# A change to a kernel

A Trainium2 kernel in raw Bass. Each change is traced through the code before it is run; then its result is given, and at the end why.

## The inputs

From the reference program:

~~~python
D_MODEL = 1024
BATCH = 1
SEQ = 1024
DEPTH = 1
CHUNK = 64
PLE_DIM = 256
EPS = 1e-6
SSM_WIDTH = D_MODEL // 2
SSM_GROUP = 16
SSM_GROUPS = SSM_WIDTH // SSM_GROUP
SSM_STATE = 64
DT_MIN = 1e-3
DT_MAX = 1e-1
N_HEADS = 8
HEAD_DIM = 64
ATTN_WIDTH = N_HEADS * HEAD_DIM
IDX_HEADS = 8
IDX_DIM = 32
TOPK_MAX = 256
Q_BLOCK = 128
ROPE_THETA = 10000.0
IN_SIZES = (SSM_WIDTH, ATTN_WIDTH, ATTN_WIDTH, ATTN_WIDTH, IDX_HEADS * IDX_DIM, IDX_DIM, IDX_HEADS, D_MODEL, D_MODEL)
IN_COLS = sum(IN_SIZES)
N_EXPERTS = 32
TOP_K = 4
D_FF = D_MODEL
SWIGLU_LIMIT = 7.0
SWIGLU_ALPHA = 1.702
kernel_name = 'hybrid_s5_dsa_moe_ple_block'
~~~

The reference program's inputs, by name, type and shape:

~~~text
x: float32 [1, 1024, 1024]
p: float32 [1, 1, 1024, 256]
w_in: float32 [1, 1024, 4392]
b_gates: float32 [1, 2048]
lam_re: float32 [1, 32, 64]
lam_im: float32 [1, 32, 64]
log_dt: float32 [1, 32]
b_re: float32 [1, 32, 64, 16]
b_im: float32 [1, 32, 64, 16]
c_re: float32 [1, 32, 16, 64]
c_im: float32 [1, 32, 16, 64]
d_skip: float32 [1, 32, 16]
w_glu: float32 [1, 512, 512]
b_glu: float32 [1, 512]
w_ssm_br: float32 [1, 512, 1024]
w_attn_br: float32 [1, 512, 1024]
w_o: float32 [1, 1024, 1024]
norm_mix: float32 [1, 1024]
norm_ffn: float32 [1, 1024]
w_router: float32 [1, 1024, 32]
b_router: float32 [1, 32]
w_gate: float32 [1, 32, 1024, 1024]
b_gate: float32 [1, 32, 1024]
w_up: float32 [1, 32, 1024, 1024]
b_up: float32 [1, 32, 1024]
w_down: float32 [1, 32, 1024, 1024]
b_down: float32 [1, 32, 1024]
w_ple_gate: float32 [1, 1024, 1024]
w_ple_proj: float32 [1, 256, 1024]
norm_final: float32 [1024]
~~~

## The kernel

This version passes the check below. Parts that the changes do not touch are left out, as marked.

~~~python
# ... lines 1 to 5 stand in the diff
F32 = mybir.dt.float32
BF16 = mybir.dt.bfloat16
U32 = mybir.dt.uint32
I32 = mybir.dt.int32
ALU = mybir.AluOpType
ACT = mybir.ActivationFunctionType
AX = mybir.AxisListType
P = 128
D = 1024
SEQ = 1024
EPS = 1e-6
KC = D // P
TT = SEQ // P
HALF = 512
GROUPS, GCH, STATE = 32, 16, 64
SSM = GROUPS * GCH
PAIRS = GROUPS // 2
STEP = P // GCH
CHUNKS = SEQ // STEP
HEADS, HD = 8, 64
AW = HEADS * HD
IH, ID = 8, 32
TOPK = 256
PLE = 256
EXPERTS, TOP = 32, 4
# ... lines 31 to 52 left out
class Order:
    def __init__(self, eng, sem):
        self.eng, self.sem, self.n, self.said = eng, sem, 0, {}
    def go(self, ins):
        self.n += 1
        return ins.then_inc(self.sem, 1)
    def wait(self):
        self.eng.wait_ge(self.sem, self.n)
    def then(self, ins):
        self.go(ins)
        self.wait()
    def tell(self, ins, sem):
        self.said[sem.name] = self.said.get(sem.name, 0) + 1
        ins.then_inc(sem, 1)
        self.eng.wait_ge(sem, self.said[sem.name])
def norm_and_ssm(nc, I, S, hT, y2T, psb, const):
    ctx, sems = ExitStack(), []
    with ctx:
        sb = lambda n, s, d=F32: ctx.enter_context(nc.sbuf_tensor("a_" + n, s, d))
        sem = lambda n: own_sem(nc, sems, "a_" + n)
        x_all = sb("x_all", [P, TT, D])
        flat = x_all[:, :, :].rearrange("p a b -> p (a b)")
# ... lines 75 to 102 left out
        x_in, w_in_, par_in = [sem(f"x_in{i}") for i in range(TT)], sem("w_in"), sem("par_in")
# ... lines 104 to 114 left out
        sq_done, inner_done, sig_done, gel_done = sem("sq_done"), sem("inner_done"), sem("sig_done"), sem("gel_done")
# ... lines 116 to 118 left out
        ident = const["ident"]
# ... lines 120 to 216 left out
        def _(dve):
# ... lines 218 to 223 left out
            def wide(a, like):
                for _ in range(len(like.shape) - len(a.shape)):
                    a = a.unsqueeze(len(a.shape))
                return a.broadcast_to(list(like.shape))
# ... lines 228 to 311 left out
            for n in range(8):
                i, b = n // 4, n % 4
                src = psb[6 + i][:, b * P:(b + 1) * P].rearrange("p (j g h) -> p g j h", g=2, h=GCH)
# ... lines 315 to 480 left out
def attention(nc, I, S, hT, y2T, oT, psb, const):
    ctx, sems = ExitStack(), []
    with ctx:
        sb = lambda n, s, d=F32: ctx.enter_context(nc.sbuf_tensor("b_" + n, s, d))
        sem = lambda n: own_sem(nc, sems, "b_" + n)
# ... lines 486 to 499 left out
        turn = sb("turn", [P, 2, AW // 2])
# ... lines 501 to 504 left out
        ident = const["ident"]
        w_in_ = [sem(f"w_in{s}") for s in range(3)]
# ... lines 507 to 515 left out
        N_QK = 2 * TT
# ... lines 517 to 575 left out
        def _(act):
            for t, name in ((cos, "t_cos"), (sin, "t_sin")):
                act.dma_start(t[:, :, :], I[name].rearrange("(t p) n -> p t n", p=P)).then_inc(rope_in, 16)
            for t in range(TT):
                cols = slice(t * P, (t + 1) * P)
                src = psb[4 + t % 4][:, :].rearrange("p (b n) -> p b n", b=4)
# ... lines 582 to 603 left out
            for t in range(TT):
                act.wait_ge(proj_ready, N_QK + t + 1)
                src = psb[(N_QK + t) % 4][:, :].rearrange("p (j two d) -> p j two d", two=2, d=HD)
# ... lines 607 to 705 left out
        def _(pe):
            mm = nc.tensor.matmul
# ... lines 708 to 814 left out
class Pass:
    def __init__(self, nc, sems, psb, att, tiles, depth):
        self.heads = [(i, h) for i in tiles for h in range(HEADS)]
        self.n, self.depth, self.psb, self.att = len(self.heads), depth, psb, att
        self.width = 2 * SEQ // depth
        sem = lambda n: own_sem(nc, sems, f"b{depth}_{n}")
        self.s_ready, self.m_done, self.e_done, self.pt_ready = sem("s_ready"), sem("m_done"), sem("e_done"), sem("pt_ready")
# ... lines 822 to 834 left out
    def turned(self, n):
        return (self.psb[2], self.psb[3]) if self.depth == 2 else (self.psb[2 + n % 2],)
NT = 208
WIDTHS = (128, 136, 144, 160, NT)
# ... lines 839 to 841 left out
REC = 4
NO_ROW = SEQ * TOP
def rsqrt(v, o, out, a, t):
    o.then(v.tensor_scalar(t.bitcast(I32), a.bitcast(I32), 1, None, ALU.logical_shift_right))
    o.then(v.tensor_scalar(out.bitcast(I32), t.bitcast(I32), -1.0, float(0x5F3759DF), ALU.mult, ALU.add))
    for _ in range(4):
        o.then(v.scalar_tensor_tensor(t, out, 1.0, out, ALU.mult, ALU.mult))
# ... lines 849 to 855 stand in the diff
        sem = lambda n: own_sem(nc, sems, "c_" + n)
        w_ab = sb("w_ab", [P, 4, D])
        w_o = sb("w_o", [P, KC, D])
        gate = sb("gate", [P, 2, HALF])
# ... lines 860 to 862 left out
        h2 = sb("h2", [P, 2, D])
        h2T = sb("h2T", [P, 2, KC, P])
        gain = sb("gain", [P, D])
        w_r = sb("w_r", [P, KC, EXPERTS])
# ... lines 867 to 895 stand in the diff
        gm_in = [sem(f"gm_in{s}") for s in range(2)]
        x_in = [sem(f"x_in{s}") for s in range(2)]
        br_ready, mix_done = sem("br_ready"), sem("mix_done")
# ... lines 899 to 908 stand in the diff
        def _(sp):
            sp.dma_start(w_ab[:, :, :], I["w_attn_br"][0].rearrange("(k p) n -> p k n", p=P)).then_inc(w_in_, 16)
            for m in range(2 * KC):
# ... lines 912 to 914 left out
                cols = slice(t * HALF, (t + 1) * HALF)
                sp.dma_start(gate[:, m % 2, :], S["gate_a"][b, :, cols]).then_inc(gm_in[m % 2], 16)
                sp.dma_start(mix_s[:, m % 2, :], S["mix_s"][b, :, cols]).then_inc(gm_in[m % 2], 16)
                if m == 1:
                    sp.dma_start(w_o[:, :, :], I["w_o"][0].rearrange("(k p) n -> p k n", p=P)).then_inc(wo_in, 16)
            for i in range(TT + 1):
# ... lines 921 to 924 left out
                if i >= 1:
                    rows = slice((i - 1) * P, i * P)
# ... lines 927 to 961 stand in the diff
            with nc.allow_non_contiguous_dma(reason="small rows, repeated over partitions"):
                act.dma_start(gain[:, :], I["norm_ffn"][0].unsqueeze(0).broadcast_to([P, D])).then_inc(par_in, 16)
                act.dma_start(b_r[:, :], I["b_router"][0].unsqueeze(0).broadcast_to([P, EXPERTS])).then_inc(par_in, 16)
                act.dma_start(w_r[:, :, :], I["w_router"][0].rearrange("(k p) e -> p k e", p=P)).then_inc(par_in, 16)
                act.dma_start(tri[:, :], I["t_tri"]).then_inc(par_in, 16)
# ... lines 967 to 972 left out
            for i in range(TT):
                act.wait_ge(r1_done, i + 1)
                if i:
                    act.wait_ge(sq_done, i)
                nc.scalar.activation(sq[:, :], r1[:, i % 2, :], ACT.Square, accum_out=ssq[:, 0, i:i + 1]).then_inc(sq_done, 1)
# ... lines 978 to 991 stand in the diff
                b, t = m // 2, m % 2
                to = mixT[:, b, t * HALF:(t + 1) * HALF]
                dve.wait_ge(br_ready, m + 1)
                dve.wait_ge(gm_in[m % 2], 32 * (m // 2 + 1))
                o.then(v.tensor_tensor(to, psb[m % 4][:, :], gate[:, m % 2, :], ALU.mult))
                o.tell(v.tensor_tensor(to, to, mix_s[:, m % 2, :], ALU.add), mix_done)
            for i in range(TT + 1):
                if i < TT:
                    dve.wait_ge(x_in[i % 2], 16 * (i // 2 + 1))
                    dve.wait_ge(o_ready, i + 1)
                    if i >= 2:
                        dve.wait_ge(r1_out[i % 2], 32 * (i // 2))
                    half = lambda b: (r1[:, i % 2, b * HALF:(b + 1) * HALF], psb[2 * (i % 2) + b][:, :], x_t[:, i % 2, b * HALF:(b + 1) * HALF])
                    o.then(v.tensor_tensor(*half(0), ALU.add))
                    o.tell(v.tensor_tensor(*half(1), ALU.add), r1_done)
                    dve.wait_ge(sq_done, i + 1)
                    one = lambda r: ssq[:, r, i:i + 1]
                    o.then(v.tensor_scalar(one(0), one(0), 1.0 / D, EPS, ALU.mult, ALU.add))
                    rsqrt(v, o, one(1), one(0), one(2))
                    o.tell(v.scalar_tensor_tensor(h2[:, i % 2, :], r1[:, i % 2, :], one(1), gain[:, :], ALU.mult, ALU.mult), h2_done)
# ... lines 1012 to 1077 stand in the diff
            pe.wait_ge(b_in, 48)
            for j in range(6):
                last = nc.tensor.transpose(psb[4 + j // 2][:, (j % 2) * P:(j % 2 + 1) * P], b_nat[:, j, :], ident)
            last.then_inc(bt_ready, 1)
            pe.wait_ge(w_in_, 16)
            for m in range(2 * KC):
# ... lines 1084 to 1088 left out
                last.then_inc(br_ready, 1)
# ... lines 1090 to 1092 left out
            for i in range(TT + 2):
# ... lines 1094 to 1108 left out
                if i >= 2:
                    n = i - 2
                    pe.wait_ge(ht_used, 2 * n + 2)
                    if n >= 2:
                        pe.wait_ge(lg_done, n - 1)
# ... lines 1114 to 1130 stand in the diff
        sem = lambda n: own_sem(nc, sems, "d_" + n)
        w_g, w_u, w_d = (sb(n, [P, NCW, KC, CW]) for n in ("w_g", "w_u", "w_d"))
        x_rows, x_rows2 = sb("x_rows", [P, D]), sb("x_rows2", [NT2, D])
        xT = sb("xT", [P, KC, NT])
        aT = sb("aT", [P, KC, NT])
        yT = sb("yT", [P, 2, NT])
        y_rows, y_rows2 = sb("y_rows", [P, D]), sb("y_rows2", [NT2, D])
        g_sb, s_sb, u_sb = sb("g_sb", [P, 2, NT]), sb("s_sb", [P, 2, NT]), sb("u_sb", [P, 2, NT])
        nxt, nxt2 = sb("nxt", [P, REC]), sb("nxt2", [NT2, REC])
# ... lines 1140 to 1146 stand in the diff
        rows_clear = sem("rows_clear")
        sp_held, pool_held = sem("sp_held"), sem("pool_held")
        cur_ready, gu_ready, g_done, gu_read, s_done, a_done = (sem(n) for n in ("cur_ready", "gu_ready", "g_done", "gu_read", "s_done", "a_done"))
        xt_ready, xt_used, yd_ready, yt_done, yr_ready, yr_done = (sem(n) for n in ("xt_ready", "xt_used", "yd_ready", "yt_done", "yr_ready", "yr_done"))
        block = ctx.enter_context(nc.Block())
        def held(eng, own):
            eng.sem_inc(own, 1)
# ... lines 1154 to 1162 left out
        def _(sp):
# ... lines 1164 to 1168 left out
            def body(w, first):
# ... lines 1170 to 1172 left out
                sp.dma_start(b_nxt[:, :, :], bias_all[:, bass.ds(e, 1), :, :].rearrange("p a j b -> p (a j) b")).then_inc(b_in, 16)
# ... lines 1174 to 1179 left out
                for c in range(NCW):
                    if not first:
# ... lines 1182 to 1188 stand in the diff
                pool.dma_start(nxt[:, :], S["list"][bass.ds(w * NT, P), :]).then_inc(list_in, 16)
                pool.dma_start(nxt2[:, :], S["list"][bass.ds(w * NT + P, NT2), :]).then_inc(list_in, 16)
                pool.wait_ge(list_in, 32 * (w + 1))
                held(pool, pool_held)
                for t, n, s in ((x_rows, nxt, x_in), (x_rows2, nxt2, x2_in)):
                    nc.gpsimd.indirect_dma_start(out=t[:, :], out_offset=None, in_=S["h2"],
                                                 in_offset=bass.IndirectOffsetOnAxis(ap=n[:, 0:1].bitcast(U32), axis=0),
                                                 bounds_check=SEQ - 1, oob_is_err=False).then_inc(s, 16)
            def body(w, first):
# ... lines 1198 to 1202 left out
                for t, n in ((y_rows, cur), (y_rows2, cur2)):
                    nc.gpsimd.indirect_dma_start(out=S["ys"], out_offset=bass.IndirectOffsetOnAxis(ap=n[:, 1:2].bitcast(U32), axis=0),
                                                 in_=t[:, :], in_offset=None, bounds_check=NO_ROW - 1, oob_is_err=False).then_inc(y_out, 16)
                pool.wait_ge(y_out, 32 * (w + 1))
# ... lines 1207 to 1212 stand in the diff
        @block.scalar
        def _(act):
            def turned_rows(w):
                for r, (k0, k1) in enumerate(XR):
                    act.wait_ge(xt_ready, len(XR) * w + r + 1)
                    nc.scalar.copy(xT[:, k0:k1, :], psb[XB[r]][:, 0:(k1 - k0) * NT].rearrange("p (k n) -> p k n", n=NT)).then_inc(xt_used, 1)
            def body(w, first):
                for b in range(KC):
                    act.wait_ge(g_done, KC * w + b + 1)
# ... lines 1222 to 1225 left out
                    nc.scalar.activation(s_sb[:, b % 2, :], g_sb[:, b % 2, :], ACT.Sigmoid, scale=1.702).then_inc(s_done, 1)
                turned_rows(w + 1)
                for b in range(KC + 1):
# ... lines 1229 to 1234 left out
                    if b >= 2 and b % 2 == 0:
                        r = b // 2 - 1
                        act.wait_ge(yr_ready, 4 * w + r + 1)
                        src = psb[5 + r % 2]
# ... lines 1239 to 1244 stand in the diff
        def _(dve):
            v = nc.vector
            def body(w, first):
# ... lines 1248 to 1256 left out
                for b in range(KC + 1):
                    if b < KC:
                        src, s = psb[b % 3], b % 2
# ... lines 1260 to 1262 left out
                        v.tensor_scalar(g_sb[:, s, :], src[:, 0:NT], b_cur[:, 0, b:b + 1], SWIGLU_LIMIT, ALU.add, ALU.min).then_inc(g_done, 1)
                        v.tensor_scalar(u_sb[:, s, :], src[:, CW:CW + NT], b_cur[:, 1, b:b + 1], SWIGLU_LIMIT, ALU.add, ALU.min).then_inc(gu_read, 1)
                        dve.wait_ge(gu_read, KC * w + b + 1)
                        v.tensor_scalar(u_sb[:, s, :], u_sb[:, s, :], -SWIGLU_LIMIT, 1.0, ALU.max, ALU.add).then_inc(dve_step, 1)
                    if b >= 1:
                        s = (b - 1) % 2
                        dve.wait_ge(s_done, KC * w + b)
# ... lines 1270 to 1275 stand in the diff
            mm, tr = nc.tensor.matmul, nc.tensor.transpose
            def turn_rows(w):
                pe.wait_ge(x_in, 16 * (w + 1))
                pe.wait_ge(x2_in, 16 * (w + 1))
                if not isinstance(w, int):
                    pe.wait_ge(yr_done, 4 * (w - 1))
                for r, (k0, k1) in enumerate(XR):
                    for k in range(k0, k1):
                        at = (k - k0) * NT
                        tr(psb[XB[r]][:, at:at + P], x_rows[:, k * P:(k + 1) * P], ident)
                        last = tr(psb[XB[r]][:, at + P:at + NT], x_rows2[:, k * P:(k + 1) * P], ident[0:NT2, 0:NT2])
                    last.then_inc(xt_ready, 1)
# ... lines 1288 to 1326 left out
            def body(w, first):
                width = pe.snap(width_reg, min_val=0, max_val=len(WIDTHS) - 1)
                for n, wd in enumerate(WIDTHS):
# ... lines 1330 to 1337 stand in the diff
    ctx, sems = ExitStack(), []
# ... lines 1339 to 1355 stand in the diff
        res = sb("res", [P, 2, D])
        ident = const["ident"]
        w_in_, gain_in = sem("w_in"), sem("gain_in")
# ... lines 1359 to 1366 stand in the diff
            def load(i):
# ... lines 1368 to 1377 stand in the diff
                sp.wait_ge(res_done, i + 1)
                if i + NB < TT:
                    load(i + NB)
                sp.dma_start(out[0, i * P:(i + 1) * P, :], res[:, i % 2, :]).then_inc(outs[i % 2], 16)
            for s in range(2):
                sp.wait_ge(outs[s], 16 * (TT // 2))
# ... lines 1384 to 1398 stand in the diff
                nc.scalar.activation(sq[:, :], r[:, i % NB, :], ACT.Square, accum_out=ssq[:, 0, i:i + 1]).then_inc(sq_done, 1)
        @block.vector
        def _(dve):
            v = nc.vector
            o = Order(dve, dve_step)
            def gather_sum(i):
                s = i % NB
                dve.wait_ge(t_in[s], 48 * (i // NB + 1))
# ... lines 1407 to 1409 left out
                o.wait()
# ... lines 1411 to 1413 left out
            for i in range(TT):
                s = i % 2
                if i + 1 < TT:
                    gather_sum(i + 1)
# ... lines 1418 to 1425 stand in the diff
                o.then(v.tensor_scalar(one(0), one(0), 1.0 / D, EPS, ALU.mult, ALU.add))
                rsqrt(v, o, one(1), one(0), one(2))
# ... lines 1428 to 1431 left out
        def _(pe):
            mm = nc.tensor.matmul
# ... lines 1434 to 1465 stand in the diff
    with ctx:
        sb = lambda n, s, d=F32: ctx.enter_context(nc.sbuf_tensor(n, s, d))
        dram = lambda n, s, d=F32: nc.dram_tensor("s_" + n, s, d, kind="Internal").ap()
# ... lines 1469 to 1488 stand in the diff
        'w_down', 'b_down', 'w_ple_gate', 'w_ple_proj', 'norm_final']
# ... lines 1490 to 1497 left out
def kernel(**inputs):
# ... lines 1499 to 1504 left out
    ins = {n: nc.dram_tensor(n, a.shape, _mybir.dt.from_np(a.dtype), kind="ExternalInput").ap() for n, a in arrays.items()}
# ... lines 1506 to 1509 left out
~~~

## The check

Each version is built for the chip and then run in the instruction-level simulator with its race detector on. The run must end, and the outputs must be finite and agree with the reference within bounds. A version can fail by a data race, a semaphore race, a deadlock, NaN or inf, wrong values, a read of memory that it has not written, or a refusal by the build. The simulator fills memory that was never written with NaN and refuses most reads of bytes that still belong to an earlier tile.

## Change 1, to the kernel above

~~~diff
--- before.py
+++ after.py
@@ -1,5 +1,6 @@
 import math
 from contextlib import ExitStack
+from types import SimpleNamespace
 import numpy as np
 import concourse.bass as bass
 from concourse import mybir
@@ -849,7 +850,35 @@
         o.then(v.tensor_tensor(t, t, a, ALU.mult))
         o.then(v.tensor_scalar(t, t, -0.5, 1.5, ALU.mult, ALU.add))
         o.then(v.tensor_tensor(out, out, t, ALU.mult))
-def mix_and_route(nc, I, S, oT, mixT, items_sb, class_sb, bias_all, psb, const):
+def route_buffers(space):
+    flat = space.rearrange("p b t -> p (b t)")
+    used = 0
+    def sb(n, shape, dtype=F32):
+        nonlocal used
+        size = math.prod(shape[1:])
+        words = size // 2 if dtype == BF16 else size
+        part = flat[:, used:used + words]
+        used += words
+        if dtype != F32:
+            part = part.bitcast(dtype)
+        names = "abcd"[:len(shape) - 1]
+        return part.rearrange(f"p ({' '.join(names)}) -> p {' '.join(names)}", **dict(zip(names, shape[1:])))
+    R = SimpleNamespace()
+    R.logits = sb("logits", [P, TT, EXPERTS])
+    R.tri16, R.ones16 = sb("tri16", [P, P], BF16), sb("ones16", [P, P], BF16)
+    R.iota_e, R.iota_w = sb("iota_e", [P, EXPERTS]), sb("iota_w", [P, 1])
+    R.rec = sb("rec", [P, TT, TOP, REC])
+    R.v8, R.i8 = sb("v8", [P, TT, 8]), sb("i8", [P, TT, 8], U32)
+    R.i4f = sb("i4f", [P, TT, TOP])
+    R.wts, R.wsum = sb("wts", [P, TT, TOP]), sb("wsum", [P, 2, TT])
+    R.hot = sb("hot", [P, TOP, TT, EXPERTS])
+    R.hsum, R.hsum16 = sb("hsum", [P, TT, EXPERTS]), sb("hsum16", [P, TT, EXPERTS], BF16)
+    R.place, R.picked = sb("place", [P, TT, EXPERTS]), sb("picked", [P, TT, EXPERTS])
+    R.cnt = sb("cnt", [P, 9, EXPERTS])
+    R.slot_f, R.slot_u = sb("slot_f", [P, TOP, TT]), sb("slot_u", [P, TOP, TT], U32)
+    R.item_e, R.cls, R.item_i = sb("item_e", [P, 1]), sb("cls", [P, 1]), sb("item_i", [P, 2], I32)
+    return R
+def mix_and_route(nc, I, S, oT, mixT, R, bias_all, psb, const):
     ctx, sems = ExitStack(), []
     with ctx:
         sb = lambda n, s, d=F32: ctx.enter_context(nc.sbuf_tensor("c_" + n, s, d))
@@ -867,29 +896,10 @@
         b_r = sb("b_r", [P, EXPERTS])
         sq = sb("sq", [P, D])
         ssq = sb("ssq", [P, 4, TT])
-        logits = sb("logits", [P, TT, EXPERTS])
-        v8 = sb("v8", [P, TT, 8])
-        i8 = sb("i8", [P, TT, 8], U32)
-        i4f = sb("i4f", [P, TT, TOP])
-        wts = sb("wts", [P, TT, TOP])
-        wsum = sb("wsum", [P, 2, TT])
-        iota_e = sb("iota_e", [P, EXPERTS])
-        iota_w = sb("iota_w", [P, 1])
-        hot = sb("hot", [P, TOP, TT, EXPERTS])
-        hsum = sb("hsum", [P, TT, EXPERTS])
-        hsum16 = sb("hsum16", [P, TT, EXPERTS], BF16)
         tri = sb("tri", [P, P])
-        tri16, ones16 = sb("tri16", [P, P], BF16), sb("ones16", [P, P], BF16)
-        place = sb("place", [P, TT, EXPERTS])
-        picked = sb("picked", [P, TT, EXPERTS])
-        cnt = sb("cnt", [P, 9, EXPERTS])
-        slot_f = sb("slot_f", [P, TOP, TT])
-        slot_u = sb("slot_u", [P, TOP, TT], U32)
-        rec = sb("rec", [P, TT, TOP, REC])
         empty = sb("empty", [P, LIST // P, REC])
-        item_e, cls = sb("item_e", [P, 1]), sb("cls", [P, 1])
-        item_i = sb("item_i", [P, 2], I32)
         b_nat = sb("b_nat", [P, 6, P])
+        logits, tri16, ones16, rec = R.logits, R.tri16, R.ones16, R.rec
         ident = const["ident"]
         dve_step, act_step = sem("dve_step"), sem("act_step")
         w_in_, wo_in, par_in = sem("w_in"), sem("wo_in"), sem("par_in")
@@ -899,10 +909,7 @@
         o_ready, r1_done, sq_done, h2_done = sem("o_ready"), sem("r1_done"), sem("sq_done"), sem("h2_done")
         r1_out = [sem(f"r1_out{s}") for s in range(2)]
         ht_ready, ht_used, lg_ready, lg_done = sem("ht_ready"), sem("ht_used"), sem("lg_ready"), sem("lg_done")
-        sh_done, e_done = sem("sh_done"), sem("e_done")
-        hs_done, pos_ready, slots_done, items_done = sem("hs_done"), sem("pos_ready"), sem("slots_done"), sem("items_done")
-        list_clear, pool_step, pool_const, list_out, item_out, item_back, w_out = (
-            sem(n) for n in ("list_clear", "pool_step", "pool_const", "list_out", "item_out", "item_back", "w_out"))
+        list_clear, pool_step = sem("list_clear"), sem("pool_step")
         b_in, bt_ready = sem("b_in"), sem("bt_ready")
         block = ctx.enter_context(nc.Block())
         @block.sync
@@ -927,35 +934,23 @@
                     sp.wait_ge(h2_done, i)
                     sp.dma_start(S["r1"][rows, :], r1[:, (i - 1) % 2, :]).then_inc(r1_out[(i - 1) % 2], 16)
                     sp.dma_start(S["h2"][rows, :], h2[:, (i - 1) % 2, :]).then_inc(r1_out[(i - 1) % 2], 16)
-            sp.wait_ge(items_done, 1)
-            with nc.allow_non_contiguous_dma(reason="512 bytes"):
-                sp.dma_start(S["items"].rearrange("c n -> n c"), item_i[:, :]).then_inc(item_out, 16)
-            sp.wait_ge(item_out, 16)
-            sp.dma_start(class_sb[:, :], S["items"][1:2, :]).then_inc(item_back, 16)
             for s in range(2):
                 sp.wait_ge(r1_out[s], 16 * TT)
-            sp.wait_ge(item_back, 16)
         @block.gpsimd
         def _(pool):
             g = nc.gpsimd
-            g.iota(iota_e[:, :], pattern=[[1, EXPERTS]], base=0, channel_multiplier=0, allow_small_or_imprecise_dtypes=True).then_inc(pool_const, 1)
-            g.iota(iota_w[:, :], pattern=[[1, 1]], base=0, channel_multiplier=1, allow_small_or_imprecise_dtypes=True).then_inc(pool_const, 1)
+            pool.wait_ge(br_ready, 2 * KC)
+            g.iota(R.iota_e[:, :], pattern=[[1, EXPERTS]], base=0, channel_multiplier=0, allow_small_or_imprecise_dtypes=True).then_inc(pool_step, 1)
+            g.iota(R.iota_w[:, :], pattern=[[1, 1]], base=0, channel_multiplier=1, allow_small_or_imprecise_dtypes=True).then_inc(pool_step, 1)
             g.memset(empty[:, :, :], 0.0).then_inc(pool_step, 1)
-            pool.wait_ge(pool_step, 1)
+            pool.wait_ge(pool_step, 3)
             g.iota(empty[:, :, 0:2].bitcast(U32), pattern=[[0, LIST // P], [0, 2]], base=NO_ROW, channel_multiplier=0).then_inc(pool_step, 1)
             g.memset(rec[:, :, :, :], 0.0).then_inc(pool_step, 1)
-            pool.wait_ge(pool_step, 3)
+            pool.wait_ge(pool_step, 5)
             pool.dma_start(S["list"].rearrange("(p n) r -> p n r", p=P), empty[:, :, :]).then_inc(list_clear, 16)
             g.iota(rec[:, :, :, 0].bitcast(U32), pattern=[[P, TT], [0, TOP]], base=0, channel_multiplier=1).then_inc(pool_step, 1)
             g.iota(rec[:, :, :, 1].bitcast(U32), pattern=[[P * TOP, TT], [1, TOP]], base=0, channel_multiplier=TOP).then_inc(pool_step, 1)
-            pool.wait_ge(pool_step, 5)
             pool.wait_ge(list_clear, 16)
-            pool.wait_ge(slots_done, 1)
-            for k in range(TOP):
-                for i in range(TT):
-                    g.indirect_dma_start(out=S["list"], out_offset=bass.IndirectOffsetOnAxis(ap=slot_u[:, k, i:i + 1], axis=0),
-                                         in_=rec[:, i, k, :], in_offset=None).then_inc(list_out, 16)
-            pool.wait_ge(list_out, 16 * TOP * TT)
         @block.scalar
         def _(act):
             o = Order(act, act_step)
@@ -978,14 +973,12 @@
                 for b in range(2):
                     act.wait_ge(ht_ready, 2 * i + b + 1)
                     nc.scalar.copy(h2T[:, i % 2, 4 * b:4 * b + 4, :], psb[4 + b][:, :].rearrange("p (b n) -> p b n", b=4)).then_inc(ht_used, 1)
-            act.wait_ge(sh_done, 1)
-            nc.scalar.activation(wts[:, :, :], wts[:, :, :], ACT.Exp).then_inc(e_done, 1)
-            o.wait()
         @block.vector
         def _(dve):
             v = nc.vector
             o = Order(dve, dve_step)
             dve.wait_ge(par_in, 64)
+            dve.wait_ge(br_ready, 2 * KC)
             o.go(v.tensor_copy(tri16[:, :], tri[:, :]))
             o.go(v.memset(ones16[:, :], 1.0))
             for m in range(2 * KC):
@@ -1012,66 +1005,6 @@
                 if i >= 1:
                     dve.wait_ge(lg_ready, i)
                     o.tell(v.tensor_tensor(logits[:, i - 1, :], psb[6 + (i - 1) % 2][:, 0:EXPERTS], b_r[:, :], ALU.add), lg_done)
-            for i in range(TT):
-                o.go(v.max(v8[:, i, :], logits[:, i, :]))
-            o.wait()
-            for i in range(TT):
-                o.go(v.max_index(i8[:, i, :], v8[:, i, :], logits[:, i, :]))
-            o.tell(v.tensor_tensor(wts[:, :, :], v8[:, :, 0:TOP], v8[:, :, 0:1].broadcast_to([P, TT, TOP]), ALU.subtract), sh_done)
-            o.wait()
-            o.then(v.tensor_copy(i4f[:, :, :], i8[:, :, 0:TOP]))
-            dve.wait_ge(pool_const, 2)
-            shape = [P, TT, EXPERTS]
-            for k in range(TOP):
-                o.go(v.tensor_tensor(hot[:, k], iota_e[:, :].unsqueeze(1).broadcast_to(shape), i4f[:, :, k:k + 1].broadcast_to(shape), ALU.is_equal))
-            o.wait()
-            o.go(v.tensor_tensor(hsum[:, :, :], hot[:, 0], hot[:, 1], ALU.add))
-            o.then(v.tensor_tensor(picked[:, :, :], hot[:, 2], hot[:, 3], ALU.add))
-            o.tell(v.tensor_tensor(hsum16[:, :, :], hsum[:, :, :], picked[:, :, :], ALU.add), hs_done)
-            dve.wait_ge(e_done, 1)
-            o.then(v.tensor_reduce(wsum[:, 0, :], wts[:, :, :], AX.X, ALU.add))
-            o.then(v.reciprocal(wsum[:, 1, :], wsum[:, 0, :]))
-            dve.wait_ge(pool_step, 5)
-            o.then(v.tensor_tensor(rec[:, :, :, 2], wts[:, :, :], wsum[:, 1, :].unsqueeze(2).broadcast_to([P, TT, TOP]), ALU.mult))
-            dve.wait_ge(pos_ready, 1)
-            COUNT, ITEMS_OF, ONE, END, FIRST, CLASS, SHARE, REST, EDGE = range(9)
-            c = lambda n: cnt[:, n, :]
-            wide = lambda n: c(n).unsqueeze(1).broadcast_to(shape)
-            o.then(v.tensor_copy(c(COUNT), psb[1][:, 0:EXPERTS]))
-            o.then(v.tensor_scalar(c(ITEMS_OF), c(COUNT), 0.0, None, ALU.is_gt))
-            for n in range(1, -(-SEQ // NT)):
-                o.then(v.scalar_tensor_tensor(c(ITEMS_OF), c(COUNT), float(n * NT), c(ITEMS_OF), ALU.is_gt, ALU.add))
-            o.then(v.memset(c(ONE), 1.0))
-            o.then(v.tensor_tensor_scan(c(END), c(ONE), c(ITEMS_OF), 0.0, ALU.mult, ALU.add))
-            o.then(v.tensor_tensor(c(FIRST), c(END), c(ITEMS_OF), ALU.subtract))
-            o.then(v.tensor_scalar(c(FIRST), c(FIRST), float(NT), None, ALU.mult))
-            o.go(v.memset(c(CLASS), 0.0))
-            o.then(v.memset(c(SHARE), float(WIDTHS[0])))
-            for n in range(len(WIDTHS) - 1):
-                o.then(v.scalar_tensor_tensor(c(EDGE), c(ITEMS_OF), float(WIDTHS[n]), c(COUNT), ALU.mult, ALU.is_lt))
-                o.go(v.tensor_tensor(c(CLASS), c(CLASS), c(EDGE), ALU.add))
-                o.then(v.scalar_tensor_tensor(c(SHARE), c(EDGE), float(WIDTHS[n + 1] - WIDTHS[n]), c(SHARE), ALU.mult, ALU.add))
-            o.then(v.tensor_scalar(c(REST), c(SHARE), -1.0, float(NT), ALU.mult, ALU.add))
-            number = psb[0][:, 0:TT * EXPERTS].rearrange("p (t e) -> p t e", t=TT)
-            o.then(v.tensor_tensor(place[:, :, :], number, wide(FIRST), ALU.add))
-            for n in range(1, -(-SEQ // NT)):
-                o.then(v.tensor_scalar(c(EDGE), c(SHARE), float(n), None, ALU.mult))
-                o.then(v.tensor_tensor(picked[:, :, :], number, wide(EDGE), ALU.is_ge))
-                o.then(v.tensor_tensor(picked[:, :, :], picked[:, :, :], wide(REST), ALU.mult))
-                o.then(v.tensor_tensor(place[:, :, :], place[:, :, :], picked[:, :, :], ALU.add))
-            for k in range(TOP):
-                o.then(v.tensor_tensor(picked[:, :, :], hot[:, k], place[:, :, :], ALU.mult))
-                o.then(v.tensor_reduce(slot_f[:, k, :], picked[:, :, :], AX.X, ALU.add))
-            o.tell(v.tensor_copy(slot_u[:, :, :], slot_f[:, :, :]), slots_done)
-            o.then(v.tensor_scalar(c(EDGE), c(END), iota_w[:, 0:1], None, ALU.is_le))
-            o.then(v.tensor_reduce(item_e[:, :], c(EDGE), AX.X, ALU.add))
-            o.then(v.tensor_scalar(item_e[:, :], item_e[:, :], float(EXPERTS - 1), None, ALU.min))
-            o.then(v.tensor_scalar(c(EDGE), iota_e[:, :], item_e[:, 0:1], None, ALU.is_equal))
-            o.then(v.tensor_tensor(c(EDGE), c(EDGE), c(CLASS), ALU.mult))
-            o.then(v.tensor_reduce(cls[:, :], c(EDGE), AX.X, ALU.add))
-            o.then(v.tensor_copy(items_sb[:, 0:1], c(END)[0:1, EXPERTS - 1:EXPERTS]))
-            o.then(v.tensor_copy(item_i[:, 1:2], cls[:, :]))
-            o.tell(v.tensor_copy(item_i[:, 0:1], item_e[:, :]), items_done)
         @block.tensor
         def _(pe):
             mm = nc.tensor.matmul
@@ -1114,17 +1047,10 @@
                     for k in range(KC):
                         last = mm(psb[6 + n % 2][:, 0:EXPERTS], h2T[:, n % 2, k, :], w_r[:, k, :], start=k == 0, stop=k == KC - 1)
                     last.then_inc(lg_ready, 1)
-            pe.wait_ge(hs_done, 1)
-            for i in range(TT):
-                for j in range(i + 1):
-                    mm(psb[0][:, i * EXPERTS:(i + 1) * EXPERTS], (tri16 if j == i else ones16)[:, :], hsum16[:, j, :], start=j == 0, stop=j == i)
-            for j in range(TT):
-                last = mm(psb[1][:, 0:EXPERTS], ones16[:, :], hsum16[:, j, :], start=j == 0, stop=j == TT - 1)
-            last.then_inc(pos_ready, 1)
     clear_sems(nc, sems)
 CW = 256
 NCW = D // CW
-def experts(nc, I, S, items_sb, class_sb, bias_all, psb, const):
+def experts(nc, I, S, R, items_sb, class_sb, bias_all, psb, const):
     ctx, sems = ExitStack(), []
     with ctx:
         sb = lambda n, s, d=F32: ctx.enter_context(nc.sbuf_tensor("d_" + n, s, d))
@@ -1140,7 +1066,17 @@
         cur, cur2 = sb("cur", [P, REC]), sb("cur2", [NT2, REC])
         b_nxt, b_cur = sb("b_nxt", [P, 3, KC]), sb("b_cur", [P, 3, KC])
         e_sb = sb("e_sb", [1, 1], I32)
+        PK = PLE // P
+        w_proj = sb("w_proj", [P, PK, D])
+        p_all = sb("p_all", [P, TT, PLE])
+        pT = sb("pT", [P, 2, PK, P])
+        pp = sb("pp", [P, 2, D])
         ident = const["ident"]
+        sh_done, e_done, routed = sem("sh_done"), sem("e_done"), sem("routed")
+        hs_done, pos_ready, slots_done, items_done = sem("hs_done"), sem("pos_ready"), sem("slots_done"), sem("items_done")
+        list_out, item_out, item_back = sem("list_out"), sem("item_out"), sem("item_back")
+        ple_in, p_ready, pt_done, pp_ready, pp_done = (sem(n) for n in ("ple_in", "p_ready", "pt_done", "pp_ready", "pp_done"))
+        pp_out = [sem(f"pp_out{s}") for s in range(2)]
         wg_in, wu_in, wd_in = ([sem(f"{n}{c}") for c in range(NCW)] for n in ("wg_in", "wu_in", "wd_in"))
         e_in, b_in, list_in, x_in, x2_in, y_out = (sem(n) for n in ("e_in", "b_in", "list_in", "x_in", "x2_in", "y_out"))
         dve_step = sem("dve_step")
@@ -1182,7 +1118,18 @@
                         sp.wait_ge(yd_ready, KC * w - KC + 2 * c + 2)
                     sp.dma_start(w_d[:, c], I["w_down"][0][bass.ds(e, 1), :, c * CW:(c + 1) * CW]
                                  .rearrange("a (k p) n -> p (a k) n", p=P)).then_inc(wd_in[c], 16)
+            sp.dma_start(p_all[:, :, :], I["p"][0, 0].rearrange("(t p) n -> p t n", p=P)).then_inc(ple_in, 16)
+            sp.dma_start(w_proj[:, :, :], I["w_ple_proj"][0].rearrange("(k p) n -> p k n", p=P)).then_inc(ple_in, 16)
+            sp.wait_ge(items_done, 1)
+            with nc.allow_non_contiguous_dma(reason="512 bytes"):
+                sp.dma_start(S["items"].rearrange("c n -> n c"), R.item_i[:, :]).then_inc(item_out, 16)
+            sp.wait_ge(item_out, 16)
+            sp.dma_start(class_sb[:, :], S["items"][1:2, :]).then_inc(item_back, 16)
+            sp.wait_ge(item_back, 16)
+            held(sp, sp_held)
             loop(sp, body)
+            for s in range(2):
+                sp.wait_ge(pp_out[s], 16 * (TT // 2))
         @block.gpsimd
         def _(pool):
             def fetch(w):
@@ -1207,6 +1154,13 @@
             nc.gpsimd.memset(x_rows[:, :], 0.0).then_inc(rows_clear, 1)
             nc.gpsimd.memset(x_rows2[:, :], 0.0).then_inc(rows_clear, 1)
             pool.wait_ge(rows_clear, 2)
+            pool.wait_ge(slots_done, 1)
+            for k in range(TOP):
+                for i in range(TT):
+                    nc.gpsimd.indirect_dma_start(out=S["list"], out_offset=bass.IndirectOffsetOnAxis(ap=R.slot_u[:, k, i:i + 1], axis=0),
+                                         in_=R.rec[:, i, k, :], in_offset=None).then_inc(list_out, 16)
+            pool.wait_ge(list_out, 16 * TOP * TT)
+            pool.wait_ge(items_done, 1)
             fetch(0)
             loop(pool, body)
             pool.wait_ge(list_in, 32)
@@ -1239,6 +1193,19 @@
                         cols = slice(r * 2 * P, (r + 1) * 2 * P)
                         nc.scalar.activation(y_rows[:, cols], src[:, 0:2 * P], ACT.Copy, scale=cur[:, 2:3])
                         nc.scalar.activation(y_rows2[:, cols], src[0:NT2, 2 * P:4 * P], ACT.Copy, scale=cur2[:, 2:3]).then_inc(yr_done, 1)
+            act.wait_ge(sh_done, 1)
+            nc.scalar.activation(R.wts[:, :, :], R.wts[:, :, :], ACT.Exp).then_inc(e_done, 1)
+            for i in range(TT):
+                act.wait_ge(p_ready, i + 1)
+                nc.scalar.copy(pT[:, i % 2], psb[2 + i % 2][:, 0:PLE].rearrange("p (b n) -> p b n", b=PK)).then_inc(pt_done, 1)
+                if i >= 2:
+                    act.wait_ge(pp_out[i % 2], 16 * (i // 2))
+                for b in range(2):
+                    act.wait_ge(pp_ready, 2 * i + b + 1)
+                    nc.scalar.copy(pp[:, i % 2, b * HALF:(b + 1) * HALF], psb[4 + b][:, :]).then_inc(pp_done, 1)
+                act.wait_ge(pp_done, 2 * i + 2)
+                act.dma_start(S["pp"][i * P:(i + 1) * P, :], pp[:, i % 2, :]).then_inc(pp_out[i % 2], 16)
+            act.wait_ge(items_done, 1)
             turned_rows(0)
             loop(act, body)
         @block.vector
@@ -1270,6 +1237,65 @@
                         v.tensor_tensor(s_sb[:, s, :], s_sb[:, s, :], g_sb[:, s, :], ALU.mult).then_inc(dve_step, 1)
                         dve.wait_ge(dve_step, 2 * KC * w + min(b + 1, KC) + b)
                         v.tensor_tensor(aT[:, b - 1, :], s_sb[:, s, :], u_sb[:, s, :], ALU.mult).then_inc(a_done, 1)
+            o = Order(dve, routed)
+            for i in range(TT):
+                o.go(v.max(R.v8[:, i, :], R.logits[:, i, :]))
+            o.wait()
+            for i in range(TT):
+                o.go(v.max_index(R.i8[:, i, :], R.v8[:, i, :], R.logits[:, i, :]))
+            o.tell(v.tensor_tensor(R.wts[:, :, :], R.v8[:, :, 0:TOP], R.v8[:, :, 0:1].broadcast_to([P, TT, TOP]), ALU.subtract), sh_done)
+            o.wait()
+            o.then(v.tensor_copy(R.i4f[:, :, :], R.i8[:, :, 0:TOP]))
+            shape = [P, TT, EXPERTS]
+            for k in range(TOP):
+                o.go(v.tensor_tensor(R.hot[:, k], R.iota_e[:, :].unsqueeze(1).broadcast_to(shape), R.i4f[:, :, k:k + 1].broadcast_to(shape), ALU.is_equal))
+            o.wait()
+            o.go(v.tensor_tensor(R.hsum[:, :, :], R.hot[:, 0], R.hot[:, 1], ALU.add))
+            o.then(v.tensor_tensor(R.picked[:, :, :], R.hot[:, 2], R.hot[:, 3], ALU.add))
+            o.tell(v.tensor_tensor(R.hsum16[:, :, :], R.hsum[:, :, :], R.picked[:, :, :], ALU.add), hs_done)
+            dve.wait_ge(e_done, 1)
+            o.then(v.tensor_reduce(R.wsum[:, 0, :], R.wts[:, :, :], AX.X, ALU.add))
+            o.then(v.reciprocal(R.wsum[:, 1, :], R.wsum[:, 0, :]))
+            o.then(v.tensor_tensor(R.rec[:, :, :, 2], R.wts[:, :, :], R.wsum[:, 1, :].unsqueeze(2).broadcast_to([P, TT, TOP]), ALU.mult))
+            dve.wait_ge(pos_ready, 1)
+            COUNT, ITEMS_OF, ONE, END, FIRST, CLASS, SHARE, REST, EDGE = range(9)
+            c = lambda n: R.cnt[:, n, :]
+            wide = lambda n: c(n).unsqueeze(1).broadcast_to(shape)
+            o.then(v.tensor_copy(c(COUNT), psb[1][:, 0:EXPERTS]))
+            o.then(v.tensor_scalar(c(ITEMS_OF), c(COUNT), 0.0, None, ALU.is_gt))
+            for n in range(1, -(-SEQ // NT)):
+                o.then(v.scalar_tensor_tensor(c(ITEMS_OF), c(COUNT), float(n * NT), c(ITEMS_OF), ALU.is_gt, ALU.add))
+            o.then(v.memset(c(ONE), 1.0))
+            o.then(v.tensor_tensor_scan(c(END), c(ONE), c(ITEMS_OF), 0.0, ALU.mult, ALU.add))
+            o.then(v.tensor_tensor(c(FIRST), c(END), c(ITEMS_OF), ALU.subtract))
+            o.then(v.tensor_scalar(c(FIRST), c(FIRST), float(NT), None, ALU.mult))
+            o.go(v.memset(c(CLASS), 0.0))
+            o.then(v.memset(c(SHARE), float(WIDTHS[0])))
+            for n in range(len(WIDTHS) - 1):
+                o.then(v.scalar_tensor_tensor(c(EDGE), c(ITEMS_OF), float(WIDTHS[n]), c(COUNT), ALU.mult, ALU.is_lt))
+                o.go(v.tensor_tensor(c(CLASS), c(CLASS), c(EDGE), ALU.add))
+                o.then(v.scalar_tensor_tensor(c(SHARE), c(EDGE), float(WIDTHS[n + 1] - WIDTHS[n]), c(SHARE), ALU.mult, ALU.add))
+            o.then(v.tensor_scalar(c(REST), c(SHARE), -1.0, float(NT), ALU.mult, ALU.add))
+            number = psb[0][:, 0:TT * EXPERTS].rearrange("p (t e) -> p t e", t=TT)
+            o.then(v.tensor_tensor(R.place[:, :, :], number, wide(FIRST), ALU.add))
+            for n in range(1, -(-SEQ // NT)):
+                o.then(v.tensor_scalar(c(EDGE), c(SHARE), float(n), None, ALU.mult))
+                o.then(v.tensor_tensor(R.picked[:, :, :], number, wide(EDGE), ALU.is_ge))
+                o.then(v.tensor_tensor(R.picked[:, :, :], R.picked[:, :, :], wide(REST), ALU.mult))
+                o.then(v.tensor_tensor(R.place[:, :, :], R.place[:, :, :], R.picked[:, :, :], ALU.add))
+            for k in range(TOP):
+                o.then(v.tensor_tensor(R.picked[:, :, :], R.hot[:, k], R.place[:, :, :], ALU.mult))
+                o.then(v.tensor_reduce(R.slot_f[:, k, :], R.picked[:, :, :], AX.X, ALU.add))
+            o.tell(v.tensor_copy(R.slot_u[:, :, :], R.slot_f[:, :, :]), slots_done)
+            o.then(v.tensor_scalar(c(EDGE), c(END), R.iota_w[:, 0:1], None, ALU.is_le))
+            o.then(v.tensor_reduce(R.item_e[:, :], c(EDGE), AX.X, ALU.add))
+            o.then(v.tensor_scalar(R.item_e[:, :], R.item_e[:, :], float(EXPERTS - 1), None, ALU.min))
+            o.then(v.tensor_scalar(c(EDGE), R.iota_e[:, :], R.item_e[:, 0:1], None, ALU.is_equal))
+            o.then(v.tensor_tensor(c(EDGE), c(EDGE), c(CLASS), ALU.mult))
+            o.then(v.tensor_reduce(R.cls[:, :], c(EDGE), AX.X, ALU.add))
+            o.then(v.tensor_copy(items_sb[:, 0:1], c(END)[0:1, EXPERTS - 1:EXPERTS]))
+            o.then(v.tensor_copy(R.item_i[:, 1:2], R.cls[:, :]))
+            o.tell(v.tensor_copy(R.item_i[:, 0:1], R.item_e[:, :]), items_done)
             loop(dve, body)
         @block.tensor
         def _(pe):
@@ -1330,8 +1356,35 @@
                     with pe.If(width == n):
                         item(w, first, wd)
             width_reg = pe.alloc_register("item_width")
+            pe.wait_ge(hs_done, 1)
+            for i in range(TT):
+                for j in range(i + 1):
+                    mm(psb[0][:, i * EXPERTS:(i + 1) * EXPERTS], (R.tri16 if j == i else R.ones16)[:, :], R.hsum16[:, j, :], start=j == 0, stop=j == i)
+            for j in range(TT):
+                last = mm(psb[1][:, 0:EXPERTS], R.ones16[:, :], R.hsum16[:, j, :], start=j == 0, stop=j == TT - 1)
+            last.then_inc(pos_ready, 1)
+            pe.wait_ge(ple_in, 32)
+            for i in range(TT + 1):
+                if i < TT:
+                    if i >= 2:
+                        pe.wait_ge(pt_done, i - 1)
+                    for k in range(PK):
+                        last = tr(psb[2 + i % 2][:, k * P:(k + 1) * P], p_all[:, i, k * P:(k + 1) * P], ident)
+                    last.then_inc(p_ready, 1)
+                if i >= 1:
+                    n = i - 1
+                    pe.wait_ge(pt_done, n + 1)
+                    for b in range(2):
+                        if n >= 1:
+                            pe.wait_ge(pp_done, 2 * n + b - 1)
+                        for k in range(PK):
+                            last = mm(psb[4 + b][:, :], pT[:, n % 2, k, :], w_proj[:, k, b * HALF:(b + 1) * HALF], start=k == 0, stop=k == PK - 1)
+                        last.then_inc(pp_ready, 1)
+            pe.wait_ge(pp_done, 2 * TT)
+            pe.wait_ge(slots_done, 1)
+            pe.wait_ge(item_back, 16)
+            turn_rows(0)
             pe.reg_load(width_reg, class_sb[0:1, 0:1])
-            turn_rows(0)
             loop(pe, body)
     clear_sems(nc, sems)
 def combine(nc, I, S, out, psb, const):
@@ -1339,17 +1392,14 @@
     with ctx:
         sb = lambda n, s, d=F32: ctx.enter_context(nc.sbuf_tensor("e_" + n, s, d))
         sem = lambda n: own_sem(nc, sems, "e_" + n)
-        PK = PLE // P
         w_gate = sb("w_gate", [P, KC, D])
-        w_proj = sb("w_proj", [P, PK, D])
         gain = sb("gain", [P, D])
         NB = 4
         ys = sb("ys", [P, NB, TOP, D])
         r = sb("r", [P, NB, D])
-        p_t = sb("p_t", [P, NB, PLE])
+        pp = sb("pp", [P, NB, D])
         part = sb("part", [P, D])
         rT = sb("rT", [P, 2, KC, P])
-        pT = sb("pT", [P, 2, PK, P])
         gate = sb("gate", [P, 2, D])
         sq = sb("sq", [P, D])
         ssq = sb("ssq", [P, 3, TT])
@@ -1359,8 +1409,8 @@
         t_in = [sem(f"t_in{s}") for s in range(NB)]
         outs = [sem(f"outs{s}") for s in range(2)]
         dve_step = sem("dve_step")
-        r2_done, t_ready, t_used, g_ready, g_done, p_ready, r3_done, sq_done, res_done = (
-            sem(n) for n in ("r2_done", "t_ready", "t_used", "g_ready", "g_done", "p_ready", "r3_done", "sq_done", "res_done"))
+        r2_done, t_ready, t_used, g_ready, g_done, r3_done, sq_done, res_done = (
+            sem(n) for n in ("r2_done", "t_ready", "t_used", "g_ready", "g_done", "r3_done", "sq_done", "res_done"))
         block = ctx.enter_context(nc.Block())
         @block.sync
         def _(sp):
@@ -1368,10 +1418,9 @@
                 rows, s = slice(i * P, (i + 1) * P), i % NB
                 sp.dma_start(ys[:, s], S["ys"][i * P * TOP:(i + 1) * P * TOP, :].rearrange("(p k) d -> p k d", k=TOP)).then_inc(t_in[s], 16)
                 sp.dma_start(r[:, s, :], S["r1"][rows, :]).then_inc(t_in[s], 16)
-                sp.dma_start(p_t[:, s, :], I["p"][0, 0][rows, :]).then_inc(t_in[s], 16)
+                sp.dma_start(pp[:, s, :], S["pp"][rows, :]).then_inc(t_in[s], 16)
             load(0)
             sp.dma_start(w_gate[:, :, :], I["w_ple_gate"][0].rearrange("(k p) n -> p k n", p=P)).then_inc(w_in_, 16)
-            sp.dma_start(w_proj[:, :, :], I["w_ple_proj"][0].rearrange("(k p) n -> p k n", p=P)).then_inc(w_in_, 16)
             for i in range(1, NB):
                 load(i)
             for i in range(TT):
@@ -1384,15 +1433,17 @@
         @block.scalar
         def _(act):
             act.dma_start(gain[:, :], I["norm_final"].unsqueeze(0).broadcast_to([P, D])).then_inc(gain_in, 16)
+            def turned(i):
+                for b in range(2):
+                    act.wait_ge(t_ready, 2 * i + b + 1)
+                    nc.scalar.copy(rT[:, i % 2, 4 * b:4 * b + 4, :], psb[b][:, :].rearrange("p (b n) -> p b n", b=4)).then_inc(t_used, 1)
+            turned(0)
             for i in range(TT):
-                for b in range(2):
-                    act.wait_ge(t_ready, 3 * i + b + 1)
-                    nc.scalar.copy(rT[:, i % 2, 4 * b:4 * b + 4, :], psb[b][:, :].rearrange("p (b n) -> p b n", b=4)).then_inc(t_used, 1)
-                act.wait_ge(t_ready, 3 * i + 3)
-                nc.scalar.copy(pT[:, i % 2], psb[2][:, 0:PLE].rearrange("p (b n) -> p b n", b=PK)).then_inc(t_used, 1)
+                if i + 1 < TT:
+                    turned(i + 1)
                 for b in range(2):
                     act.wait_ge(g_ready, 2 * i + b + 1)
-                    nc.scalar.activation(gate[:, i % 2, b * HALF:(b + 1) * HALF], psb[3 + b][:, :], ACT.Sigmoid).then_inc(g_done, 1)
+                    nc.scalar.activation(gate[:, i % 2, b * HALF:(b + 1) * HALF], psb[2 + 2 * (i % 2) + b][:, :], ACT.Sigmoid).then_inc(g_done, 1)
                 act.wait_ge(r3_done, i + 1)
                 if i:
                     act.wait_ge(sq_done, i)
@@ -1418,8 +1469,7 @@
                 for b in range(2):
                     cols = slice(b * HALF, (b + 1) * HALF)
                     dve.wait_ge(g_done, 2 * i + b + 1)
-                    dve.wait_ge(p_ready, 2 * i + b + 1)
-                    o.then(v.tensor_tensor(gate[:, s, cols], gate[:, s, cols], psb[5 + b][:, :], ALU.mult))
+                    o.then(v.tensor_tensor(gate[:, s, cols], gate[:, s, cols], pp[:, i % NB, cols], ALU.mult))
                 o.tell(v.tensor_tensor(r[:, i % NB, :], r[:, i % NB, :], gate[:, s, :], ALU.add), r3_done)
                 dve.wait_ge(sq_done, i + 1)
                 one = lambda n: ssq[:, n, i:i + 1]
@@ -1434,32 +1484,27 @@
             def turn(i):
                 s = i % NB
                 pe.wait_ge(r2_done, i + 1)
-                for b in range(3):
+                for b in range(2):
                     if i:
-                        pe.wait_ge(t_used, 3 * (i - 1) + b + 1)
-                    n = 4 if b < 2 else PK
-                    for k in range(n):
-                        src = r[:, s, (4 * b + k) * P:(4 * b + k + 1) * P] if b < 2 else p_t[:, s, k * P:(k + 1) * P]
-                        last = nc.tensor.transpose(psb[b][:, k * P:(k + 1) * P], src, ident)
+                        pe.wait_ge(t_used, 2 * (i - 1) + b + 1)
+                    for k in range(4 * b, 4 * b + 4):
+                        last = nc.tensor.transpose(psb[b][:, k % 4 * P:(k % 4 + 1) * P], r[:, s, k * P:(k + 1) * P], ident)
                     last.then_inc(t_ready, 1)
             turn(0)
             for i in range(TT):
                 s = i % 2
                 if i == 0:
-                    pe.wait_ge(w_in_, 32)
-                pe.wait_ge(t_used, 3 * i + 3)
+                    pe.wait_ge(w_in_, 16)
+                if i + 1 < TT:
+                    turn(i + 1)
+                pe.wait_ge(t_used, 2 * i + 2)
                 for b in range(2):
                     cols = slice(b * HALF, (b + 1) * HALF)
-                    if i:
-                        pe.wait_ge(r3_done, i)
+                    if i >= 2:
+                        pe.wait_ge(g_done, 2 * (i - 2) + b + 1)
                     for k in range(KC):
-                        last = mm(psb[3 + b][:, :], rT[:, s, k, :], w_gate[:, k, cols], start=k == 0, stop=k == KC - 1)
+                        last = mm(psb[2 + 2 * (i % 2) + b][:, :], rT[:, s, k, :], w_gate[:, k, cols], start=k == 0, stop=k == KC - 1)
                     last.then_inc(g_ready, 1)
-                    for k in range(PK):
-                        last = mm(psb[5 + b][:, :], pT[:, s, k, :], w_proj[:, k, cols], start=k == 0, stop=k == PK - 1)
-                    last.then_inc(p_ready, 1)
-                if i + 1 < TT:
-                    turn(i + 1)
     clear_sems(nc, sems)
 def build(nc, I, out):
     ctx = ExitStack()
@@ -1469,20 +1514,21 @@
         S = {"u": dram("u", (SSM, STEP, CHUNKS)), "y": dram("y", (SSM, STEP, CHUNKS)), "k": dram("k", (GROUPS, GCH, P)),
              "mix_s": dram("mix_s", (KC, P, SEQ)), "gate_a": dram("gate_a", (KC, P, SEQ)),
              "r1": dram("r1", (SEQ, D)), "h2": dram("h2", (SEQ, D)), "list": dram("list", (LIST, REC)), "items": dram("items", (2, P), I32),
-             "ys": dram("ys", (SEQ * TOP, D))}
+             "pp": dram("pp", (SEQ, D)), "ys": dram("ys", (SEQ * TOP, D))}
         psb = Banks(ctx.enter_context(nc.psum_tensor("banks", [P, 8 * HALF], F32)))
         ident = sb("ident", [P, P])
         const = {"ident": ident[:, :]}
         items_sb, class_sb = sb("items_sb", [1, 1], I32), sb("class_sb", [1, P], I32)
         bias_all = sb("bias_all", [P, EXPERTS, 3, KC])
+        y2T = sb("y2T", [P, 4, SEQ])
         mixer = ExitStack()
         with mixer:
             hT = mixer.enter_context(nc.sbuf_tensor("hT", [P, KC, SEQ], F32))
-            y2T = mixer.enter_context(nc.sbuf_tensor("y2T", [P, 4, SEQ], F32))
             norm_and_ssm(nc, I, S, hT, y2T, psb, const)
             attention(nc, I, S, hT, y2T, y2T, psb, const)
-            mix_and_route(nc, I, S, y2T, hT, items_sb, class_sb, bias_all, psb, const)
-        experts(nc, I, S, items_sb, class_sb, bias_all, psb, const)
+            R = route_buffers(y2T[:, :, :])
+            mix_and_route(nc, I, S, y2T, hT, R, bias_all, psb, const)
+        experts(nc, I, S, R, items_sb, class_sb, bias_all, psb, const)
         combine(nc, I, S, out, psb, const)
 _INS = ['x', 'p', 'w_in', 'b_gates', 'lam_re', 'lam_im', 'log_dt', 'b_re', 'b_im', 'c_re', 'c_im', 'd_skip', 'w_glu', 'b_glu',
         'w_ssm_br', 'w_attn_br', 'w_o', 'norm_mix', 'norm_ffn', 'w_router', 'b_router', 'w_gate', 'b_gate', 'w_up', 'b_up',
~~~

### Trace

1. Hunks in order.
- Imports: `SimpleNamespace` is added.
- `route_buffers(space)`: carves `logits`, `tri16`, `rec`, `hot`, `cnt` and the rest out of one [P, 4, 1024] F32 buffer.
- `mix_and_route`: private routing tensors go and four aliases of `R` come; seven routing semaphores plus the list and item ones leave.
- SP, Pool, ACT, DVE and PE there: the routing tail goes. Pool and DVE each gain a wait `br_ready >= 2 * KC` near the top.
- `experts`: the routing tail arrives, with a `p @ w_ple_proj` stage (banks 2 to 5, `pT`, `pp`, `S["pp"]`).
- `combine`: the projection goes, `pp` is loaded, gate banks become `2 + 2 * (i % 2) + b`, and `turn(i + 1)` moves ahead of the gate matmuls.
- `build`: `y2T` moves out of the mixer stack, and `S["pp"]` is added.

2. Does the carve fit? Words per partition: logits 256, tri16 and ones16 128, iotas 33, rec 128, v8 and i8 128, i4f 32, wts and wsum 48, hot 1024, hsum 256, hsum16 128, place and picked 512, cnt 288, slots 64, the last three 4. The sum is 3029, and `y2T` has 4 * 1024 = 4096. It fits. BF16 pieces have even element counts, so `size // 2` is exact.

3. Who else uses those bytes in `mix_and_route`? The call passes `y2T` as `oT`, and the branch matmuls accumulate from the attention output. Writing `tri16`, `ones16`, `iota_e` or `rec` early would destroy operands of the branch matmuls. The added waits are meant for that: `br_ready` is raised once per m by `last.then_inc(br_ready, 1)` in `for m in range(2 * KC)`, so 16 means all sixteen groups are complete. As protection of `y2T` this is sufficient.

4. What does the DVE wait cost in progress? The new order on DVE is:
`dve.wait_ge(par_in, 64)`, `dve.wait_ge(br_ready, 2 * KC)`, two small writes, then `for m in range(2 * KC):`. Inside that loop stand `dve.wait_ge(br_ready, m + 1)`, the multiply reading `psb[m % 4]`, and the add that tells `mix_done`. So DVE empties no bank until sixteen groups are complete.

5. Can PE complete sixteen groups with no bank emptied? Banks are `m % 4`. Groups 0, 1, 2, 3 fill banks 0, 1, 2, 3. Group 4 goes to bank 0 again, the bank from which DVE is to read group 0. The PE lines 1084 to 1088 between the loop head and `last.then_inc(br_ready, 1)` are left out, so their wait is not visible. What the printed lines do fix: DVE takes group m from `psb[m % 4]` for all sixteen m, so a correct result needs group 4's write to come after the multiply for m = 0. In the earlier version, which passes the race detector, something orders these two. Any such order, direct or through another engine, has to start from a DVE increment at or after the multiply of m = 0; `mix_done` is the increment printed for it.

6. Values by hand. PE does m = 0..3 and `br_ready` becomes 4. At m = 4 it needs the release of bank 0, about `mix_done >= 1`. `mix_done` is 0. DVE sits at `br_ready >= 16` with `br_ready` = 4, and its increments of `mix_done` all follow that wait. Neither value can move. Pool also sits at `br_ready >= 16`, and SP stops after the two `gm_in` slots that it can fill without `mix_done`. No other engine raises `br_ready`: the sole printed increment is on PE.

7. Could the hidden PE lines lack a release? Then groups 4, 8 and 12 would overwrite bank 0 before the read, and DVE would multiply group 12 with the gate of m = 0; the unchanged code could not have passed with those reads unordered. The circular wait is therefore the reading that the printed lines support. It is independent of timing.

8. Is Pool's own wait part of the circle? In the earlier form Pool fed DVE through `pool_step`; now nothing in the branch loop waits on Pool, so its wait alone would merely be late. The `pool_step` counts 3 and 5 match its increments: two iotas and a memset make 3, an iota and the `rec` memset make 5.

9. `experts`, handshakes: DVE tells `sh_done`, ACT answers `e_done`, DVE tells `hs_done`, PE answers `pos_ready`, DVE gives `slots_done` and `items_done`; SP then moves `item_i` out and back, and PE waits `item_back` before `pe.reg_load(width_reg, class_sb[0:1, 0:1])`. No engine waits on a later step of its own partner. The dropped `pool_step` and `pool_const` waits concern writes from the previous function, and `clear_sems` with the block's end stands between; its body is not printed.

10. Projection stage: PE transposes tile 2 into bank 2 after `pt_done >= 1`; matmul n = 1, b = 0 waits `pp_done >= 1`, b = 1 waits 2. `pT` slot 0 is rewritten by ACT for i = 2 after ACT met `pp_ready` 4, which covers n = 0. `pp` slot reuse waits `pp_out[0] >= 16` at i = 2. These counts agree.

11. `combine`: `turn(1)` needs `r2_done >= 2`, and DVE calls `gather_sum(i + 1)` before it waits for the gate of i, so no circle forms there. Gate bank reuse at i = 2 waits `g_done >= 1` for b = 0, which is tile 0's first half. `rT` slot reuse by `turned(i + 1)` follows `g_ready` of i - 1.

12. Space in `experts`: weights 96 KiB, the other tensors with the new 26 KiB near 62, `y2T` 16, the rest under 5. That is well below the roughly 208 KiB which the Trainium skill gives as usable per partition.

13. Weighing: the routing move, the carve and the projection stage show no fault in the printed lines. The DVE wait for sixteen groups ahead of the loop that frees the four banks stops PE at group 4, DVE at the top and SP behind them, on every schedule. The forecast is a deadlock in `mix_and_route`, before any of the moved code runs.

Verdict before the run: it deadlocks (chance of passing: 3 in 100).

### Result

The version deadlocked.

~~~text
DeadlockException: Deadlock detected!
simulate(): machine quiescent with 51 timeline(s) still parked — deadlock:
  core 0 I-6696: parked on SemWait { wait: SyncWait { sync_type: semaphore, id: 110, ant_name: Some("c_mix_done"), wait_mode: sem_ge_imm, wait_value: Some(1), wait_reg: None }, receive_overhead_ns: 0 }
  core 0 I-6780: parked on SemWait { wait: SyncWait { sync_type: semaphore, id: 109, ant_name: Some("c_br_ready"), wait_mode: sem_ge_imm, wait_value: Some(16), wait_reg: None }, receive_overhead_ns: 35 }
  core 0 I-6805: parked on SemWait { wait: SyncWait { sync_type: semaphore, id: 112, ant_name: Some("c_r1_done"), wait_mode: sem_ge_imm, wait_value: Some(1), wait_reg: None }, receive_overhead_ns: 8 }
[cut]
~~~

## Trying a fix

Steps 4 to 6 hold: I-6780 is parked on c_br_ready at 16, I-6696 on c_mix_done at 1, which only DVE raises after that wait. Moving the tri16 and ones16 writes after the branch loop lets banks drain and still protects y2T.

~~~diff
--- before.py
+++ after.py
@@ -979,7 +979,4 @@
             o = Order(dve, dve_step)
             dve.wait_ge(par_in, 64)
-            dve.wait_ge(br_ready, 2 * KC)
-            o.go(v.tensor_copy(tri16[:, :], tri[:, :]))
-            o.go(v.memset(ones16[:, :], 1.0))
             for m in range(2 * KC):
                 b, t = m // 2, m % 2
@@ -989,4 +986,6 @@
                 o.then(v.tensor_tensor(to, psb[m % 4][:, :], gate[:, m % 2, :], ALU.mult))
                 o.tell(v.tensor_tensor(to, to, mix_s[:, m % 2, :], ALU.add), mix_done)
+            o.go(v.tensor_copy(tri16[:, :], tri[:, :]))
+            o.go(v.memset(ones16[:, :], 1.0))
             for i in range(TT + 1):
                 if i < TT:
~~~

DVE now waits for one branch group at a time and releases its bank. Its last wait, `br_ready >= 16`, precedes both writes into the `y2T` bytes, and later `o.then` calls count them. No space is added. The moved routing, the `sp_held` count in left-out loop lines, and the last two `pool_step` increments, which no printed line waits for, have not yet been exercised; a hidden second fault there is the main risk. Chance of passing: 83 in 100.

The patched version passed the check.

The pass confirms that the circle is gone and that the moved routing and projection stage give right values in the simulator; the patched version was not run on a chip. The patch cures the fault and adds no wait. The sentence before the patch ties I-6780 to DVE's wait, but the message names no engine: Pool has the same wait `br_ready >= 16`. The patch removes only DVE's wait, keeps Pool's, and passes, so DVE's wait is the one that closed the circle. The forecast's worry over `sp_held` rests on left-out loop lines; no fault showed there or at the last two `pool_step` increments.

## Why change 1 failed

The deciding rule comes from code and message: a wait must not precede the only work that lets its count be reached. Before the change `tri16` and `ones16` had bytes of their own, so their writes needed no wait for the branch matmuls. The Trainium skill names unsatisfiable semaphore waits as a cause of hangs, so a chip would hang too (not run).

The trace in hindsight. The forecast of the trace was right, and steps 4 to 6 decided it. Step 5 inferred the PE wait from left-out lines; the deadlock settles that, and step 7's doubt about a missing release. Step 6's "SP stops after the two `gm_in` slots" is a guess about left-out SP lines; no printed line or named engine confirms it. Step 1 is short by one: "seven routing semaphores plus the list and item ones leave" makes ten with `list_out`, `item_out` and `item_back`, while eleven names go, `w_out` included. The 3029 words of step 2, the handshake counts of steps 10 and 11 and the 26 KiB of step 12 recount correctly. The patched version passed, so the first fault hid no second one that the check finds, which agrees with steps 8 to 12.

To carry over. When a wait for a loop's full count is added to guard a reused buffer, check whether the waiting engine itself frees the few banks that the counting engine needs. If so, the wait must come after the releases that its count needs. Placing the guarded writes after the loop, as here, is one way; giving them to an engine that frees none of those banks and has behind the wait no other work that its count needs, such as Pool here, is another.
